# A change to a kernel

A Trainium2 kernel in Tile. Each change is traced through the code before it is run; then its result is given, and at the end why.

## The inputs

From the reference program:

~~~python
D_MODEL = 1024
BATCH = 1
SEQ = 256
DEPTH = 2
DIFF_QK_DIM = 64
DIFF_V_DIM = 2 * DIFF_QK_DIM
N_DIFF_HEADS = (D_MODEL // 2) // DIFF_V_DIM
DIFF_WIDTH = N_DIFF_HEADS * DIFF_V_DIM
SG_GROUP_DIM = 128
N_SG_GROUPS = (D_MODEL // 2) // SG_GROUP_DIM
SG_WIDTH = N_SG_GROUPS * SG_GROUP_DIM
MIX_WIDTH = DIFF_WIDTH + SG_WIDTH
CHUNK = 128
QK_COLS = N_DIFF_HEADS * 2 * DIFF_QK_DIM
IN_COLS = 2 * QK_COLS + DIFF_WIDTH + 2 * SG_WIDTH
ROPE_THETA = 10000.0
Q_BLOCK = 128
N_EXPERT_GROUPS = 4
EXPERTS_PER_GROUP = 8
N_EXPERTS = N_EXPERT_GROUPS * EXPERTS_PER_GROUP
TOP_K_IN_GROUP = 2
D_EXPERT = 512
DEEPNORM_ALPHA = (2.0 * DEPTH) ** 0.25
DEEPNORM_BETA = (8.0 * DEPTH) ** -0.25
LN_EPS = 1e-5
ADA_SCALE = 0.1
kernel_name = "hymba_diffattn_sgmlp_hmoe_deepnorm"
~~~

The reference program's inputs, by name, type and shape:

~~~text
x: float32 [1, 256, 1024]
c: float32 [1, 1024]
w_ada: float32 [2, 1024, 6144]
b_ada: float32 [2, 6144]
w_in: float32 [2, 1024, 2560]
lambda_q1: float32 [2, 64]
lambda_k1: float32 [2, 64]
lambda_q2: float32 [2, 64]
lambda_k2: float32 [2, 64]
subln_g: float32 [2, 128]
sg_ln_g: float32 [2, 4, 128]
sg_ln_b: float32 [2, 4, 128]
w_spatial: float32 [2, 4, 128, 128]
b_spatial: float32 [2, 4, 128]
w_out: float32 [2, 1024, 1024]
ln1_g: float32 [2, 1024]
ln1_b: float32 [2, 1024]
w_group: float32 [2, 1024, 4]
b_group: float32 [2, 4]
w_router: float32 [2, 4, 1024, 8]
b_router: float32 [2, 4, 8]
w_gate: float32 [2, 32, 1024, 512]
w_up: float32 [2, 32, 1024, 512]
w_down: float32 [2, 32, 512, 1024]
ln2_g: float32 [2, 1024]
ln2_b: float32 [2, 1024]
~~~

## The kernel

This version passes the check below. Parts that the changes do not touch are left out, as marked.

~~~python
import math
from contextlib import ExitStack
import concourse.bass as bass
import concourse.tile as tile
from concourse import mybir
from concourse._compat import with_exitstack
F32 = mybir.dt.float32
BF16 = mybir.dt.bfloat16
I32 = mybir.dt.int32
AF = mybir.ActivationFunctionType
ALU = mybir.AluOpType
AX = mybir.AxisListType
PSUM = bass.MemoryType.PSUM
P = 128
# ... lines 15 to 21 left out
def kernel_body(
    ctx: ExitStack,
    tc: tile.TileContext,
    x, c, w_ada, b_ada, w_in, lambda_q1, lambda_k1, lambda_q2, lambda_k2, subln_g,
    sg_ln_g, sg_ln_b, w_spatial, b_spatial, w_out, ln1_g, ln1_b, w_group, b_group,
    w_router, b_router, w_gate, w_up, w_down, ln2_g, ln2_b, rope_cos, rope_sin,
    out,
):
    nc = tc.nc
    V, S, G, T = nc.vector, nc.scalar, nc.gpsimd, nc.tensor
    L = w_in.shape[0]
    D = x.shape[2]
    NT = x.shape[1]
    NTC = NT // P
    KD = D // P
    DE = w_gate.shape[3]
    KF = DE // P
    NE = w_gate.shape[1]
    NG = w_group.shape[2]
    EG = NE // NG
    NQ = NE // 4
    H = 4
    ALPHA = (2.0 * L) ** 0.25
# ... lines 45 to 47 left out
    const = ctx.enter_context(tc.tile_pool(name="const", bufs=1))
    small_pool = ctx.enter_context(tc.tile_pool(name="small", bufs=1))
    TWO = ("mx", "smx", "sgst", "bnst", "mv", "rs", "nm", "attss", "attrs", "adaraw", "cn",
           "rs_vln", "rs_yln", "rs_tln", "rs_vat", "rs_yat", "rs_tat")
    class small:
        @staticmethod
        def tile(shape, dt, tag, name):
            return small_pool.tile(shape, dt, tag=tag, name=name, bufs=2 if tag in TWO else 1)
    rows = ctx.enter_context(tc.tile_pool(name="rows", bufs=1))
    pa = ctx.enter_context(tc.tile_pool(name="pa", bufs=2, space=PSUM))
    py = ctx.enter_context(tc.tile_pool(name="py", bufs=4, space=PSUM))
    pm = ctx.enter_context(tc.tile_pool(name="pm", bufs=2, space=PSUM))
    stream = []
    def add(key, src):
        stream.append((key, src))
    def add_k(keys_srcs, halves=(0, 1)):
# ... lines 64 to 71 stand in the diff
    def add_out(l):
        for hf in (1, 0):
            for h in range(2):
# ... lines 75 to 111 stand in the diff
    held, slot_of, taken = {}, {}, {}
    counts = {}
    pos = {"issued": 0, "done": 0}
    later = []
    def pump(limit=RING):
# ... lines 117 to 123 stand in the diff
                    taken[key[1], e] = nc.values_load(counts[key[1]][0:1, e:e + 1],
                                                      engines=[mybir.EngineType.SP], min_val=0, max_val=NT)
                nc.sync.dma_start(v, src, cond=taken[key[1], e] > 0)
            else:
                nc.sync.dma_start(v, src)
            held[key] = v
            pos["issued"] += 1
# ... lines 131 to 133 left out
    def done(*keys):
        for key in keys:
            held.pop(key)
            free.append(slot_of.pop(key))
            pos["done"] += 1
        pump()
    class Work:
# ... lines 141 to 143 left out
        def tile(self, shape, dt, tag, name, bufs=None):
            return self.pool.tile(shape, dt, tag=tag, name=f"{name}_{self.name}", bufs=bufs or self.sizes.get(tag, 1))
    def front_pool(l):
        return Work(f"front{l}", {"t2": 3, "aT": 2})
# ... lines 148 to 151 left out
    X = const.tile([P, NTC, KD, P], F32, name="X")
    fp = front_pool(0)
    xin = fp.tile([P, NTC, D], F32, tag="hT", name="xin")
    def Xn(tci, half=None):
        v = X[:, tci] if half is None else X[:, tci, :, half * 64:(half + 1) * 64]
        return v.rearrange("t k p -> t p k")
    badac = const.tile([P, L, 6, KD], F32, name="badac")
# ... lines 159 to 161 left out
    for tci in range(NTC):
        nc.sync.dma_start(xin[:, tci, :], x[0, tci * P:(tci + 1) * P, :])
    nc.sync.dma_start(badac, b_ada.rearrange("l (s p k) -> p l s k", s=6, k=KD))
    ident = const.tile([P, P], F32, name="ident")
    G.memset(ident, 0.0)
    G.affine_select(ident, ident, pattern=[[-1, P]], base=0, channel_multiplier=1,
                    compare_op=ALU.not_equal, fill=1.0)
    identb = const.tile([P, P], BF16, name="identb")
    V.tensor_copy(identb, ident)
    maskb = const.tile([P, P], BF16, name="maskb")
    G.memset(maskb, 0.0)
    G.affine_select(maskb, maskb, pattern=[[-1, P]], base=0, channel_multiplier=1,
                    compare_op=ALU.is_ge, fill=-3.0e37)
    onesb = const.tile([P, P], BF16, name="onesb")
    G.memset(onesb, 1.0)
    upper = const.tile([P, P], BF16, name="upper")
    G.memset(upper, 1.0)
    G.affine_select(upper, upper, pattern=[[1, P]], base=0, channel_multiplier=-1,
                    compare_op=ALU.is_gt, fill=0.0)
    iota = const.tile([P, SLOTS], F32, name="iota")
    G.iota(iota, pattern=[[1, SLOTS]], base=-int(OFF), channel_multiplier=0,
           allow_small_or_imprecise_dtypes=True)
    desc = const.tile([P, 8], F32, name="desc")
    G.iota(desc, pattern=[[-1, 8]], base=8, channel_multiplier=0, allow_small_or_imprecise_dtypes=True)
    onec = const.tile([P, 1], F32, name="onec")
# ... lines 187 to 200 left out
        G.affine_select(rws, rws, pattern=[[0, 1]], base=-r, channel_multiplier=1,
                        compare_op=ALU.not_equal, fill=1.0)
    G.affine_select(rws, rws, pattern=[[0, 1]], base=R_ADA - 1, channel_multiplier=-1,
                    compare_op=ALU.is_ge, fill=1.0)
# ... lines 205 to 224 left out
        G.affine_select(wsp, wsp, pattern=[[0, 4], [-1, P]], base=0, channel_multiplier=1,
                        compare_op=ALU.is_ge, fill=0.0)
        ps = pm.tile([P, 4, P], F32, tag="m", name=f"wTps{l}")
# ... lines 228 to 231 left out
    def setup_loads(fp):
# ... lines 233 to 249 left out
        gst = fp.tile([1, 2, 2, L * 64], F32, tag="gr", name="lamst")
# ... lines 251 to 258 left out
        def reorder(l, rg, rr):
            G.tensor_copy(wrs[l][:, :, 0:NG], rg)
            G.tensor_copy(wrs[l][:, :, NG:].rearrange("p k (g e) -> p g k e", g=NG), rr)
        for l in range(L):
            st = fp.tile([P, 3 * P], F32, tag="aT", name=f"rst{l}")
            rg = st[:, 0:KD * NG].rearrange("p (k g) -> p k g", g=NG)
            dma(rg, w_group[l].rearrange("(p k) g -> p k g", k=KD))
            rr = st[:, P:P + KD * NE].rearrange("p (g k e) -> p g k e", g=NG, e=EG)
# ... lines 267 to 269 left out
    def setup_compute():
        lst = stage.pop("lam")
        sm = const.tile([1, 2, L], F32, name="lamsm")
        for i in range(2):
            V.tensor_tensor(lst[i][:, 0, :], lst[i][:, 0, :], lst[i][:, 1, :], op=ALU.mult)
            V.tensor_reduce(sm[:, i, :], lst[i][:, 0, :].rearrange("o (l f) -> o l f", l=L), axis=AX.X, op=ALU.add)
        ex = const.tile([1, 2, L], F32, name="lamex")
        S.activation(ex, sm, AF.Exp)
        lr = const.tile([1, L], F32, name="lamrow")
        V.tensor_tensor(lr, ex[:, 1, :], ex[:, 0, :], op=ALU.subtract)
        for l in range(L):
            V.tensor_scalar_add(lr[:, l:l + 1], lr[:, l:l + 1], -lam_init(l))
        stage["lr"] = lr
    def setup_lambda():
        lr = stage.pop("lr")
        ps = pm.tile([P, 512], F32, tag="m", name="lamps")
        T.matmul(ps[:, 0:L], onec[0:1, :].to_broadcast([1, P]), lr, start=True, stop=True)
        V.tensor_copy(lam, ps[:, 0:L])
    def scale_rows(fp):
        rw = stage["rw"]
        V.tensor_scalar_mul(rw, rw, rws)
        four = fp.tile([NROW, 4, 32], F32, tag="aT", name="four")
        V.tensor_copy(four, ident[0:NROW, 0:32].unsqueeze(1).to_broadcast([NROW, 4, 32]))
        stage["four"] = four
    def split_rows(fp):
        rw, four = stage.pop("rw"), stage.pop("four")
        for c0 in (0, 512):
            sl = slice(c0, c0 + 512)
            ps = pm.tile([P, 512], F32, tag="m", name="rwps")
# ... lines 299 to 301 left out
            r1 = fp.tile([P, 512], F32, tag="t2", name="rwr")
# ... lines 303 to 306 left out
    def spread(ps, r, c0, n, start, stop):
        T.matmul(ps, pick3[:, r:r + 1].to_broadcast([P, ps.shape[0]]), rw3[:, c0:c0 + n], start=start, stop=stop)
    csl = const.tile([P, KD], F32, name="csl")
    S.activation(csl, cT, AF.Silu)
    def cs(k):
        return csl[:, k:k + 1].to_broadcast([P, 32])
    S.preload_act_table_set(LNEXP)
    modc = const.tile([P, L, 4, KD], F32, name="modc")
# ... lines 315 to 332 stand in the diff
        S.copy(r, ps)
        raw = small.tile([P, 2, KD], F32, tag="adaraw", name=f"adaraw{l}_{first}")
        for k0 in (0, 4):
            tp = pm.tile([64, 4, 2, 2, 32], F32, tag="m", name="adaT")
            for k in range(4):
                T.transpose(tp[:, k].rearrange("p w h c -> p (w h c)"), r[:, k0 + k::KD], ident)
            for h in range(2):
# ... lines 340 to 418 stand in the diff
        S.copy(r, ps)
        return r
    def gate_finish(full, r):
        for h in range(2):
            ps2 = pm.tile([P, 512], F32, tag="m", name="gtps")
            T.matmul(ps2, selg[:, h:h + 1].to_broadcast([P, P]), r, start=True, stop=True)
            S.activation(full[:, h * 512:(h + 1) * 512], ps2, AF.Identity, bias=onec)
    def rescale_step(h, r, op):
        ps = pm.tile([P, 512], F32, tag="m", name="rsps")
        spread(ps, r, h * 512, 512, True, True)
        for tci in range(NTC):
            V.tensor_tensor(Xn(tci, h), Xn(tci, h), ps.rearrange("t (p k) -> t p k", k=KD), op=op)
    def rescale(rg, rb):
        for h in range(2):
            rescale_step(h, rg, ALU.mult)
            rescale_step(h, rb, ALU.add)
    def affine_cols(l, sub):
        gc = small.tile([P, KD], F32, tag=f"gc{sub}", name=f"gc{l}_{sub}")
        bc = small.tile([P, KD], F32, tag=f"bc{sub}", name=f"bc{l}_{sub}")
# ... lines 438 to 443 left out
        V.tensor_tensor(bc, b, gc, op=ALU.mult)
        V.tensor_tensor(bc, bc, sh, op=ALU.add)
        V.tensor_tensor(gc, gc, g, op=ALU.mult)
        return gc, bc
    def rstd_of(dst, v, scale, shape, nm, meanwhile=None):
        ve = small.tile(shape, F32, tag="rs_v" + nm, name="rsv")
        V.tensor_scalar(ve, v, scale, EPS, op0=ALU.mult, op1=ALU.add)
        y = small.tile(shape, F32, tag="rs_y" + nm, name="rsy")
        S.activation(y, ve, AF.Ln)
        S.activation(y, y, AF.Exp, scale=-0.5)
        meanwhile = meanwhile or iter(())
        next(meanwhile, None)
        t = small.tile(shape, F32, tag="rs_t" + nm, name="rst")
        if shape[1] == 1:
            V.scalar_tensor_tensor(t, y, ve, y, op0=ALU.mult, op1=ALU.mult)
        else:
            V.tensor_tensor(t, y, y, op=ALU.mult)
            next(meanwhile, None)
            V.tensor_tensor(t, t, ve, op=ALU.mult)
        next(meanwhile, None)
        V.tensor_scalar(t, t, -0.5, 1.5, op0=ALU.mult, op1=ALU.add)
        next(meanwhile, None)
        V.tensor_tensor(dst, y, t, op=ALU.mult)
    def mean_rstd(st):
        mv = small.tile([P, 2], F32, tag="mv", name="mv")
        V.bn_aggr(mv, st)
        rs = small.tile([P, 1], F32, tag="rs", name="rs")
        rstd_of(rs, mv[:, 1:2], 1.0, [P, 1], "ln")
        return mv[:, 0:1], rs
    def normalise(tci):
        st = small.tile([P, 2, 6], F32, tag="bnst", name="bnst")
        flat = X[:, tci].rearrange("t k p -> t (k p)")
        for h in range(2):
            V.bn_stats(st[:, h, :], flat[:, h * 512:(h + 1) * 512])
        mu, rs = mean_rstd(st)
        V.tensor_scalar(flat, flat, mu, rs, op0=ALU.subtract, op1=ALU.mult)
    def normalise_psum(tci, ps, st):
        mu, rs = mean_rstd(st)
        nm = small.tile([P, 1], F32, tag="nm", name="nm")
        V.scalar_tensor_tensor(nm, mu, -1.0, rs, op0=ALU.mult, op1=ALU.mult)
        S.activation(Xn(tci, 1), ps[1].rearrange("t (p k) -> t p k", k=KD), AF.Identity, scale=rs, bias=nm)
        V.tensor_scalar(Xn(tci, 0), ps[0].rearrange("t (p k) -> t p k", k=KD), mu, rs,
                        op0=ALU.subtract, op1=ALU.mult)
    def transpose_X(pool, tag, tci, kk):
        ps = pool.tile([P, 4, P], F32, tag=tag, name="hTps")
        for k in range(4):
            T.transpose(ps[:, k, :], X[:, tci, kk + k, :], ident)
        return ps
    def make_hT(dst_k, gc, bc, tci, early=None):
        for kk in range(0, KD, 4):
            ps = early.pop((tci, kk)) if early else transpose_X(pm, "m", tci, kk)
            for i in range(4):
                k = kk + i
                dst = dst_k(k)[:, tci * P:(tci + 1) * P]
                if kk == 0:
                    V.tensor_scalar(dst, ps[:, i, :], gc[:, k:k + 1], bc[:, k:k + 1], op0=ALU.mult, op1=ALU.add)
                else:
                    S.activation(dst, ps[:, i, :], AF.Identity, scale=gc[:, k:k + 1], bias=bc[:, k:k + 1])
    def mixing(l, fp, y_prev, sts):
        hT = fp.tile([P, KD, NT], F32, tag="hT", name="hT")
        def section(l, s, tci):
            ps = pa.tile([P, 512], F32, tag="a", name=f"sec{l}_{s}_{tci}")
            for k in range(KD):
                T.matmul(ps, hT[:, k, tci * P:(tci + 1) * P], held["in", l, s, k // 4][:, k % 4, :],
                         start=(k == 0), stop=(k == KD - 1))
                if tci == NTC - 1 and k % 4 == 3:
                    done(("in", l, s, k // 4))
# ... lines 511 to 523 stand in the diff
                    gr1 = gate_copy(l, 2, gsum1, fp, "gr")
        if l == 0:
            for tci in range(NTC):
                G.tensor_scalar_mul(X[:, tci], X[:, tci], ALPHA)
        qk = fp.tile([P, 2, H, NT], F32, tag="qk", name="qk")
        rq = {}
        def rope(ps, which, tci):
            pv = ps.rearrange("t (m h f) -> t m h f", h=2, f=32)
            a = fp.tile([P, 8, 2, 32], F32, tag="t2", name="ropea")
            b = fp.tile([P, 8, 2, 32], F32, tag="t2", name="ropeb")
            cb = cos[:, tci, :].unsqueeze(1).to_broadcast([P, 16, 32])
            sb = sin[:, tci, :].unsqueeze(1).to_broadcast([P, 8, 32])
# ... lines 536 to 540 left out
            V.tensor_tensor(a[:, :, 1, :], a[:, :, 1, :], b[:, :, 1, :], op=ALU.add)
            rq[which, tci] = a.rearrange("t m h f -> t (m h f)")
        def qk_T(which, tci):
            a = rq.pop((which, tci))
            ps = pm.tile([P, H, P], F32, tag="m", name="qkTps")
            for h in range(H):
                T.transpose(ps[:, h, :], a[:, h * P:(h + 1) * P], ident)
            S.copy(qk[:, which, :, tci * P:(tci + 1) * P], ps)
# ... lines 549 to 552 left out
        def vs_stats():
            mv = small.tile([P, NTC, 4, 2], F32, tag="sgmv", name="sgmv")
            for tci in range(NTC):
                for g in range(4):
                    st = small.tile([P, 6], F32, tag="sgst", name="sgst")
                    V.bn_stats(st, zv[:, tci, g * P:(g + 1) * P])
                    V.bn_aggr(mv[:, tci, g, :], st)
            rs = small.tile([P, NTC, 4], F32, tag="sgrs", name="sgrs")
# ... lines 561 to 563 left out
        def vs_norm(mv, rs):
# ... lines 565 to 568 left out
            for c0, op in ((0, ALU.mult), (512, ALU.add)):
                ps = pm.tile([P, 512], F32, tag="m", name="sgps")
                spread(ps, R_SG + l, c0, 512, True, True)
# ... lines 572 to 575 left out
        def scores(h):
            s_ps = [py.tile([P, 512], F32, tag="s", name=f"s{h}_{m}") for m in range(2)]
            for qc in range(2):
                c0, c1 = kcols[qc]
# ... lines 580 to 586 left out
            e = fp.tile([P, 2, 3 * P], F32, tag="t2", name=f"e{h}")
            sm = small.tile([P, 2, 2], F32, tag="smx", name="smx")
            for qc in range(2):
                c0, c1 = kcols[qc]
# ... lines 591 to 593 left out
            for qc in range(2):
                c0, c1 = kcols[qc]
# ... lines 596 to 600 left out
            for qc in range(2):
                c0, c1 = kcols[qc]
# ... lines 603 to 607 left out
        def a_T(h):
            e = es.pop(h)
            ps = pm.tile([P, 3, P], F32, tag="m", name="aTps")
            for i in range(3):
                T.transpose(ps[:, i, :], e[:, 0, i * P:(i + 1) * P], ident)
            t = fp.tile([P, 3, P], F32, tag="aT", name=f"aT{h}")
            V.tensor_copy(t, ps)
            aTs[h] = t
        def att(h):
            vh = slice(h * P, (h + 1) * P)
# ... lines 618 to 621 left out
        def att_norm(ov, qc):
            ss = small.tile([P, H], F32, tag="attss", name="attss")
            at = fp.tile([P, H, P], F32, tag="t2", name=f"at{qc}")
            for h in range(H):
                S.activation(at[:, h, :], ov[:, h, :], AF.Square, accum_out=ss[:, h:h + 1])
            rs = small.tile([P, H], F32, tag="attrs", name="attrs")
            rstd_of(rs, ss, 1.0 / P, [P, H], "at")
            V.tensor_tensor(at, ov, rs.unsqueeze(2).to_broadcast([P, H, P]), op=ALU.mult)
            return at
        def att_T(qc, at):
            ps = pm.tile([P, H, P], F32, tag="m", name="attT")
            for h in range(H):
                T.transpose(ps[:, h, :], at[:, h, :], ident)
            V.tensor_scalar(cat[:, :, qc * P:(qc + 1) * P], ps, sublnc[:, l:l + 1], 1.0 - lam_init(l),
                            op0=ALU.mult, op1=ALU.mult)
        def spatial(wT):
            for n in range(NTC):
                ps = py.tile([P, 512], F32, tag="s", name="mix")
# ... lines 640 to 645 left out
        def u_part(g):
            ps = pa.tile([P, 512], F32, tag="a", name=f"u{g}")
            for k in range(KD):
                T.matmul(ps[:, 0:NT], held["in", l, U_, k // 4][:, k % 4, g * P:(g + 1) * P], hT[:, k, :],
                         start=(k == 0), stop=(k == KD - 1))
                if g == 3 and k % 4 == 3:
                    done(("in", l, U_, k // 4))
            S.activation(zu[:, g, :], ps[:, 0:NT], AF.Gelu)
        def rescale_part(i):
            if l == 0:
                return
            h, (r, op) = i // 2, ((R_LN2G, ALU.mult), (R_LN2B, ALU.add))[i % 2]
            ps = pm.tile([P, 512], F32, tag="m", name="rsps")
            spread(ps, r + l - 1, h * 512, 512, True, True)
            row = fp.tile([P, 512], F32, tag="t2", name="rsrow")
# ... lines 661 to 667 stand in the diff
        q1 = section(l, Q_, 1)
        rope(q0, 0, 0)
        qk_T(0, 0)
        rope(q1, 0, 1)
        if l == 0:
            scale_rows(fp)
        k0 = section(l, K_, 0)
        qk_T(0, 1)
        rope(k0, 1, 0)
# ... lines 677 to 679 left out
        fold_on(8)
        if l == 0:
            split_rows(fp)
        vs_part(0)
        qk_T(1, 1)
        vs_part(1)
        fold_on(8)
# ... lines 687 to 693 stand in the diff
        u_part(0)
        wT = spatial_T(l, fp)
        if l == 0:
            setup_compute()
        rescale_part(0)
        u_part(1)
        fold_too(4)
# ... lines 701 to 716 left out
        S.copy(vv[:, 0, :], section(l, V_, 0))
# ... lines 718 to 721 left out
        scores(3)
        S.copy(vv[:, 1, :], section(l, V_, 1))
        fold_too(8)
        ovs = [py.tile([P, 512], F32, tag="s", name=f"att{qc}").rearrange("t (h d) -> t h d", h=H) for qc in range(NTC)]
        cg = fp.tile([P, 2, D], F32, tag="hT", name="cg")
        cat = cg[:, 0, :].rearrange("p (h t) -> p h t", h=H)
        gt1 = cg[:, 1, :]
# ... lines 729 to 735 stand in the diff
        gate_finish(gt1, gr1)
        att(2)
        att(3)
        o_ps = [[], []]
        def wo(tci, h, hf):
            w = held["out", l, h, hf]
            if hf == 1:
                o_ps[tci].append(py.tile([P, 512], F32, tag="s", name=f"wo{tci}{h}"))
            for kk in range(4):
                T.matmul(o_ps[tci][h], (cat, zu)[hf][:, kk, tci * P:(tci + 1) * P], w[:, kk, :],
                         start=(hf == 1 and kk == 0), stop=(hf == 0 and kk == 3))
            if tci == NTC - 1:
                done(("out", l, h, hf))
        ats = [att_norm(ovs[tci], tci) for tci in range(NTC)]
        ovs.clear()
        for tci in range(NTC):
            for h in range(2):
                wo(tci, h, 1)
            att_T(tci, ats[tci])
        ats.clear()
        asum = None
# ... lines 757 to 763 stand in the diff
                residual(tci, h, o_ps[tci][h], gt1, fp)
            normalise(tci)
        return asum
    def residual(tci, h, ps, gt, pool):
        t = pool.tile([P, 512], F32, tag="t2", name="res")
        V.tensor_tensor(t, ps, gt[:, h * 512:(h + 1) * 512], op=ALU.mult)
        xv = Xn(tci, h)
        V.tensor_tensor(xv, xv, t.rearrange("t (p k) -> t p k", k=KD), op=ALU.add)
    def one_hot_max(lg, shape, nm, res):
        red = shape[:-1] + [1]
        n = shape[-1]
        m = small.tile(red, F32, tag="ohm" + nm, name="ohm" + nm)
        oh = small.tile(shape, F32, tag="oh" + nm, name="oh" + nm)
        f = small.tile(red, F32, tag="ohf" + nm, name="ohf" + nm)
        res += [m, oh]
        d = desc[:, 0:n]
        for _ in shape[1:-1]:
            d = d.unsqueeze(1)
        yield V.tensor_reduce(m, lg, axis=AX.X, op=ALU.max)
        yield V.tensor_tensor(oh, lg, m.to_broadcast(shape), op=ALU.is_equal)
        yield V.tensor_tensor(oh, oh, d.to_broadcast(shape), op=ALU.mult)
        yield V.tensor_reduce(f, oh, axis=AX.X, op=ALU.max)
        yield V.tensor_tensor(oh, oh, f.to_broadcast(shape), op=ALU.is_equal)
    def routing(l, wr, asum, fp):
        Xp = fp.tile([P, KD, 3 * NTC * P // 2], F32, tag="Xp", name="Xp")
        parts = Xp.bitcast(BF16).rearrange("t k (a c d) -> t a c k d", a=3, c=NTC)
        rem = []
        lgT = fp.tile([P, NT], F32, tag="sg", name="lgT")
# ... lines 792 to 798 stand in the diff
        G.tensor_tensor(rem[0], X[:, 0], parts[:, 0, 0], op=ALU.subtract)
        S.copy(parts[:, 0, 1], X[:, 1])
        rem.append(fp.tile([P, KD, P], F32, tag="XT", name="rem1"))
        G.tensor_tensor(rem[1], X[:, 1], parts[:, 0, 1], op=ALU.subtract)
        hTs = [fp.tile([P, KD // 2, NT], F32, tag="XT", name=f"hT{i}") for i in range(2)]
        def hk(k):
            return hTs[k // 4][:, k % 4]
        make_hT(hk, gc, bc, 0, early)
        S.copy(parts[:, 1, 0], rem[0])
        G.tensor_tensor(parts[:, 2, 0], rem[0], parts[:, 1, 0], op=ALU.subtract)
        for kk in (0, 4):
            early[1, kk] = transpose_X(py, "s", 1, kk)
        make_hT(hk, gc, bc, 1, early)
        S.copy(parts[:, 1, 1], rem[1])
        G.tensor_tensor(parts[:, 2, 1], rem[1], parts[:, 1, 1], op=ALU.subtract)
        rem.clear()
        NL = NG + NE
        ps = pa.tile([P, 512], F32, tag="a", name="rt")
# ... lines 817 to 820 left out
        V.tensor_copy(lgT[0:NL], ps[0:NL, 0:NT])
        S.copy(lgT[64:64 + NL], ps[64:64 + NL, 0:NT])
        ps2 = pa.tile([P, 512], F32, tag="a", name="rt2")
        lgp = ps2[:, 0:NTC * NL].rearrange("p (c n) -> p c n", c=NTC)
        for tci in range(NTC):
            spread(lgp[:, tci], R_RT, l * NL, NL, True, False)
            T.matmul(lgp[:, tci], lgT[:, tci * P:(tci + 1) * P], fold, start=False, stop=True)
# ... lines 828 to 834 stand in the diff
        le2 = lgbig[:, :, NL:NL + NE].rearrange("p c (g e) -> p c g e", g=NG)
        rg, ra, rb = [], [], []
        both = lgbig[:, :, NL + NE:].rearrange("p c (g e) -> p c g e", g=NG)
        ge = small.tile(sh3, F32, tag="ge", name="ge")
        def experts_of_groups():
            yield from one_hot_max(le, sh4, "a", ra)
            yield V.scalar_tensor_tensor(le2, ra[1], -3.0e38, le, op0=ALU.mult, op1=ALU.add)
            yield from one_hot_max(le2, sh4, "b", rb)
            yield V.tensor_tensor(both, ra[1], rb[1], op=ALU.add)
        def group():
            yield from one_hot_max(gl, sh3, "g", rg)
            yield V.tensor_tensor(ge, gl, rg[0].to_broadcast(sh3), op=ALU.subtract)
        g1 = group()
        for _ in experts_of_groups():
            next(g1, None)
        goh = rg[1]
        S.activation(ge, ge, AF.Exp)
        mk = small.tile(sh4, BF16, tag="mk", name="mk")
        V.tensor_tensor(mk, both, goh.unsqueeze(3).to_broadcast(sh4), op=ALU.mult)
        mkf = mk.rearrange("p c g e -> p c (g e)")
        ps3 = pa.tile([P, 512], F32, tag="a", name="rt3")
        pos_ps = ps3[:, 0:NTC * NE].rearrange("p (c e) -> p c e", e=NE)
# ... lines 857 to 859 left out
        cnt_ps = ps3[:, 128:128 + NE]
        T.matmul(cnt_ps, onesb, mkf[:, 0, :], start=True, stop=False)
        T.matmul(cnt_ps, onesb, mkf[:, 1, :], start=False, stop=True)
        posm = small.tile([P, NTC, NE], F32, tag="posm", name="posm")
        V.scalar_tensor_tensor(posm, mkf, -OFF, pos_ps, op0=ALU.mult, op1=ALU.add)
        def rest(pool):
            dv = small.tile([P, NTC, NG], F32, tag="dv", name="dv")
# ... lines 867 to 869 left out
            gp = small.tile([P, NTC, 1], F32, tag="gp", name="gp")
            V.tensor_reduce(gp, ge, axis=AX.X, op=ALU.add)
            V.reciprocal(gp, gp)
            V.tensor_tensor(goh, goh, gp.to_broadcast(sh3), op=ALU.mult)
            w1 = small.tile(sh3, F32, tag="w1", name="w1")
# ... lines 875 to 878 left out
            comb = small.tile(sh4, F32, tag="comb", name="comb")
            V.tensor_tensor(comb, ra[1], w1.unsqueeze(3).to_broadcast(sh4), op=ALU.mult)
            V.tensor_tensor(rb[1], rb[1], dv.unsqueeze(3).to_broadcast(sh4), op=ALU.mult)
            V.tensor_tensor(comb, comb, rb[1], op=ALU.add)
            combf = comb.rearrange("p c g e -> p c (g e)")
            counts[l] = small.tile([1, NE], I32, tag="cn", name="cn")
            V.tensor_copy(counts[l], cnt_ps[0:1, :])
            ovc = small.tile([P, NTC, NE], F32, tag="ovc", name="ovc")
# ... lines 887 to 895 left out
    def experts(l, gc, bc, Xp, posm, rest, gsum, mp):
# ... lines 897 to 899 left out
            g = mp.tile([P, NTC, 4 * SLOTS], BF16, tag="G", name=f"G{q}")
# ... lines 901 to 913 left out
        def gather(q, js=(0, 1)):
# ... lines 915 to 918 left out
            for kk in range(0, KD, 2):
# ... lines 920 to 925 left out
                for k in (kk, kk + 1):
                    for i, j in enumerate(js):
# ... lines 928 to 931 left out
                        else:
                            S.activation(dst, ps[:, k - kk, i, :], AF.Identity,
                                         scale=gc[:, k:k + 1], bias=bc[:, k:k + 1])
        y = [[py.tile([P, 512], F32, tag="s", name=f"y{tci}{h}") for h in range(2)] for tci in range(NTC)]
        wts, eos = {}, {}
        st = small.tile([P, NTC, 2, 6], F32, tag="bnst2", name="bnst2")
        def proj(i, nm):
            xt = XTs[i]
            ps = pa.tile([P, 512], F32, tag="a", name=f"{nm}{i}")
            for k in range(KD):
                for j in range(2):
                    T.matmul(ps[64 * j:64 * j + 64], xt[:, k, 64 * j:64 * j + 64],
                             held[nm, l, 2 * i + j, k // 4][:, k % 4, :], start=(k == 0), stop=(k == KD - 1))
                if k % 4 == 3:
                    done(*[(nm, l, 2 * i + j, k // 4) for j in range(2)])
            return ps
        def scatter(i, tci, hs=(0, 1)):
            wt, eo = wts[i], eos[i]
            for h in hs:
                T.matmul(y[tci][h], wt[:, tci, :], eo[:, h, :],
                         start=(i == 0), stop=(i == NE // 2 - 1))
        def add_x():
            for tci in range(NTC):
                for h in range(2):
                    T.matmul(y[tci][h], ident, Xn(tci, h), start=False, stop=False)
        def w_T(i):
            w = Ws[i // 2]
            ps = pm.tile([P, NTC, P], F32, tag="m", name="wtps")
            for tci in range(NTC):
                T.transpose(ps[:, tci, :], w[:, tci, (i % 2) * P:(i % 2 + 1) * P], ident)
            t = mp.tile([P, NTC, P], F32, tag="wt", name=f"wt{i}", bufs=1)
            S.copy(t, ps)
            wts[i] = t
        gr = gate_copy(l, 5, gsum, mp)
# ... lines 966 to 968 left out
        gt2 = rows.tile([P, D], F32, tag="row", name=f"gt{l}")
        weights(0)
        for i in range(NE // 2):
            gps = proj(i, "gate")
# ... lines 973 to 976 left out
            last = i == NE // 2 - 1
            if last:
                scatter(i - 1, 0)
                scatter(i - 1, 1)
# ... lines 981 to 983 left out
            V.tensor_tensor(a, sg, ups, op=ALU.mult)
            if i == 0:
                gate_finish(gt2, gr)
                gather(0, (1,))
            if i % 2 == 0 and i // 2 + 1 < NQ:
                selection(i // 2 + 1)
            if 0 < i and not last:
# ... lines 991 to 997 stand in the diff
                if not last:
                    scatter(i - 1, 1)
                wts.pop(i - 1)
                eos.pop(i - 1)
            w_T(i)
            if i % 2 == 1 and i // 2 + 1 < NQ:
# ... lines 1004 to 1026 stand in the diff
                add_x()
                if l + 1 < L:
                    affine[l + 1] = affine_cols(l + 1, 0)
        S.preload_act_table_set(LNEXP)
        for tci in range(NTC):
            scatter(NE // 2 - 1, tci, (1,))
            V.bn_stats(st[:, tci, 1, :], y[tci][1])
        sts = [st[:, tci] for tci in range(NTC)]
        return y, sts, ovc, ci, gt2
    def spill(l, gc, bc, Xp, ovc, ci, gt, y, sts, mp):
        n = nc.values_load(ci[0:1, 0:1], min_val=0, max_val=NT)
        with tc.If(n > SLOTS):
# ... lines 1039 to 1042 left out
            for k in range(KD):
                ps = pa.tile([P, 512], F32, tag="a", name="ovh")
# ... lines 1045 to 1048 left out
                S.activation(Xp[:, k, 0:NT], ps[:, 0:NT], AF.Identity, scale=gc[:, k:k + 1], bias=bc[:, k:k + 1])
            with tc.For_i(0, NE, 1) as e:
                for kk in range(KF):
                    f0 = kk * P
                    wg = mp.tile([P, KD, P], F32, tag="XT", name="ovg", bufs=3)
                    G.dma_start(wg, w_gate[l][bass.ds(e, 1), :, f0:f0 + P].rearrange(
                        "o (p k) f -> p (o k) f", k=KD))
                    wu = mp.tile([P, KD, P], F32, tag="XT", name="ovu", bufs=3)
                    G.dma_start(wu, w_up[l][bass.ds(e, 1), :, f0:f0 + P].rearrange(
                        "o (p k) f -> p (o k) f", k=KD))
                    wd = mp.tile([P, D], F32, tag="eo", name="ovd", bufs=1)
                    G.dma_start(wd, w_down[l][bass.ds(e, 1), f0:f0 + P, :].rearrange("o p f -> p (o f)"))
                    gps = pa.tile([P, 512], F32, tag="a", name="ovgp")
                    ups = pa.tile([P, 512], F32, tag="a", name="ovup")
# ... lines 1063 to 1065 left out
                    aT = mp.tile([P, NT], F32, tag="sg", name="ova", bufs=1)
                    S.activation(aT, gps[:, 0:NT], AF.Silu)
                    V.tensor_tensor(aT, aT, ups[:, 0:NT], op=ALU.mult)
                    for tci in range(NTC):
                        for h in range(2):
                            T.matmul(y[tci][h], aT[:, tci * P:(tci + 1) * P], wd[:, h * 512:(h + 1) * 512],
                                     start=(kk == 0), stop=(kk == KF - 1))
                for tci in range(NTC):
                    for h in range(2):
                        t = mp.tile([P, 512], F32, tag="t2", name="ovt")
# ... lines 1076 to 1078 left out
                        V.tensor_tensor(xv, xv, t.rearrange("t (p k) -> t p k", k=KD), op=ALU.add)
            for tci in range(NTC):
                for h in range(2):
                    T.matmul(y[tci][h], ident, Xn(tci, h), start=True, stop=True)
                    V.bn_stats(sts[tci][:, h, :], y[tci][h])
    y, sts = None, None
    early, affine = {}, {}
    for l in range(L):
        if l == 0:
            copies = setup_loads(fp)
            pump()
            for f in copies:
                f()
# ... lines 1092 to 1098 stand in the diff
            load_spatial(l, fp)
        asum = mixing(l, fp, y, sts)
        fp.stack.close()
        mp = moe_pool(l)
        gc, bc, Xp, posm, rest, gsum = routing(l, wrs[l], asum, mp)
        y, sts, ovc, ci, gt2 = experts(l, gc, bc, Xp, posm, rest, gsum, mp)
        spill(l, gc, bc, Xp, ovc, ci, gt2, y, sts, mp)
        S.preload_act_table_set(LNEXP)
        if l + 1 == L:
            fg = mp.tile([P, D], F32, tag="XT", name="fing", bufs=3)
            fb = []
            for h in range(2):
                ps = pa.tile([P, 512], F32, tag="a", name="fingps")
                spread(ps, R_LN2G + l, h * 512, 512, True, True)
                S.copy(fg[:, h * 512:(h + 1) * 512], ps)
            for h in range(2):
                fb.append(pm.tile([P, 512], F32, tag="m", name="finbps"))
                spread(fb[h], R_LN2B + l, h * 512, 512, True, True)
            mv = small.tile([P, NTC, 2], F32, tag="fmv", name="fmv")
            for tci in range(NTC):
                V.bn_aggr(mv[:, tci, :], sts[tci])
            rs = small.tile([P, NTC], F32, tag="frs", name="frs")
            os = [mp.tile([P, D], F32, tag="XT", name=f"o{tci}", bufs=3) for tci in range(NTC)]
            pieces = [(tci, h, slice(h * 512, (h + 1) * 512)) for tci in range(NTC) for h in range(2)]
            def centre():
                for tci, h, cs in pieces:
                    yield V.scalar_tensor_tensor(os[tci][:, cs], y[tci][h], mv[:, tci, 0:1], fg[:, cs],
# ... lines 1126 to 1128 left out
            for _ in centred:
                pass
            for tci, h, cs in pieces:
                o = os[tci][:, cs]
                V.scalar_tensor_tensor(o, o, rs[:, tci:tci + 1], fb[h], op0=ALU.mult, op1=ALU.add)
                (nc.sync if h else S).dma_start(out[0, tci * P:(tci + 1) * P, cs], o)
        mp.stack.close()
_INS = ['x', 'c', 'w_ada', 'b_ada', 'w_in', 'lambda_q1', 'lambda_k1', 'lambda_q2', 'lambda_k2', 'subln_g',
        'sg_ln_g', 'sg_ln_b', 'w_spatial', 'b_spatial', 'w_out', 'ln1_g', 'ln1_b', 'w_group', 'b_group',
        'w_router', 'b_router', 'w_gate', 'w_up', 'w_down', 'ln2_g', 'ln2_b']
# ... lines 1139 to 1161 left out
    for i, (shape, dtype) in enumerate(_OUTS):
# ... lines 1163 to 1168 left out
~~~

## The check

Each version is built for the chip and then run in the instruction-level simulator with its race detector on. The run must end, and the outputs must be finite and agree with the reference within bounds. A version can fail by a data race, a semaphore race, a deadlock, NaN or inf, wrong values, a read of memory that it has not written, or a refusal by the build. The simulator fills memory that was never written with NaN and refuses most reads of bytes that still belong to an earlier tile. Tile gives a tile its slot at its first write; tiles of one tag take their slots in the order in which the code first writes them, while other ready work may be reordered; a deadlock over slots is found when the kernel is built.

## Change 1, to the kernel above

~~~diff
--- before.py
+++ after.py
@@ -64,8 +64,12 @@
         for hf in halves:
             for key, w in keys_srcs:
                 add(key + (hf,), w.rearrange("(p k) f -> p k f", k=KD)[:, 4 * hf:4 * hf + 4, :])
-    def add_ada(l, qs, halves=(0, 1)):
-        add_k([(("ada", l, q), w_ada[l][:, q * 512:(q + 1) * 512]) for q in qs], halves)
+    ADA_COLS = {"s1": (0, 2048), "g1": (2048, 3072), "s2": (3072, 5120), "g2": (5120, 6144)}
+    def add_ada(l, part, ks):
+        c0, c1 = ADA_COLS[part]
+        n = 2048 // (c1 - c0)
+        for k in ks:
+            add(("ada", l, part, k), w_ada[l].rearrange("(p k) f -> p k f", k=KD)[:, n * k:n * k + n, c0:c1])
     def add_in(l, secs):
         for s in secs:
             add_k([(("in", l, s), w_in[l][:, s * 512:(s + 1) * 512])])
@@ -75,37 +79,39 @@
                 src = (w_out[l][hf * 512:(hf + 1) * 512, h * 512:(h + 1) * 512]
                        .rearrange("(k p) f -> p k f", p=P))
                 add(("out", l, h, hf), src)
+    def down_parts(l, i):
+        if (l, i) == (L - 1, NE // 2 - 1):
+            return [((0, 4), (0, 512)), ((0, 2), (512, 1024)), ((2, 4), (512, 1024))]
+        return [((0, 2), (0, 1024)), ((2, 4), (0, 1024))]
     def add_experts(l):
         for e in range(0, NE, 2):
             for nm, w in (("gate", w_gate), ("up", w_up)):
                 add_k([((nm, l, e + j), w[l, e + j]) for j in (0, 1)])
-            for h in range(2):
-                step = 2 if (l, e, h) == (L - 1, NE - 2, 1) else KF
-                for k0 in range(0, KF, step):
-                    for j in (0, 1):
-                        add(("down", l, e + j, h, k0), w_down[l, e + j][:, h * 512:(h + 1) * 512]
-                            .rearrange("(k p) f -> p k f", p=P)[:, k0:k0 + step, :])
+            for part in down_parts(l, e // 2):
+                ks, cs_ = part
+                for j in (0, 1):
+                    add(("down", l, e + j, part), w_down[l, e + j].rearrange("(p k) f -> p k f", k=KF)
+                        [:, ks[0]:ks[1], cs_[0]:cs_[1]])
     Q_, K_, V_, U_, VS_ = 0, 1, 2, 3, 4
     for l in range(L):
         if l == 0:
-            for q in range(4):
-                add_ada(0, [q])
+            add_ada(0, "s1", range(8))
             add_in(l, [Q_])
         if l > 0:
-            add_ada(l, [4, 5])
+            add_ada(l, "g1", range(4))
             add_in(l, [Q_])
         add_in(l, [K_, VS_])
-        add_ada(l, [6, 7, 8, 9], (0,))
+        add_ada(l, "s2", range(4))
         add_in(l, [U_])
         if l + 1 < L:
-            add_ada(l + 1, [0, 1, 2, 3], (0,))
+            add_ada(l + 1, "s1", range(4))
         add_in(l, [V_])
         if l + 1 < L:
-            add_ada(l, [4, 5])
-            add_ada(l + 1, [0, 1, 2, 3], (1,))
+            add_ada(l, "g1", range(4))
+            add_ada(l + 1, "s1", range(4, 8))
         add_out(l)
-        add_ada(l, [6, 7, 8, 9], (1,))
-        add_ada(l, [10, 11])
+        add_ada(l, "s2", range(4, 8))
+        add_ada(l, "g2", range(4))
         add_experts(l)
     slots = [ring.tile([P, 4 * 512], F32, tag=f"w{i}", name=f"w{i}") for i in range(RING)]
     free = list(range(RING))
@@ -117,7 +123,7 @@
         while pos["issued"] < len(stream) and pos["issued"] - pos["done"] < limit:
             key, src = stream[pos["issued"]]
             slot_of[key] = free.pop(0)
-            v = slots[slot_of[key]].rearrange("p (k f) -> p k f", k=4)[:, 0:src.shape[1], :]
+            v = slots[slot_of[key]].rearrange("p (k f) -> p k f", f=src.shape[2])[:, 0:src.shape[1], :]
             e = key[2] if key[0] in ("gate", "up", "down") else -1
             if e >= UNCOND:
                 if (key[1], e) not in taken:
@@ -315,18 +321,20 @@
     def ada_add(l, first, raw):
         src = 0 if first == 0 else 3
         V.tensor_tensor(modc[:, l, first:first + 2, :], raw, badac[:, l, src:src + 2, :], op=ALU.add)
-    def ada_sum(l, base, folded):
-        ps = pa.tile([P, 512], F32, tag="a", name=f"ada{l}_{base}")
-        for j in range(4):
-            T.matmul(ps[32 * j:32 * j + 32], onec.to_broadcast([P, 32]),
-                     held["ada", l, base, 0][:, j, :], start=True, stop=folded == KD)
-        done(("ada", l, base, 0))
+    def ada_sum(l, part, folded, meanwhile=None):
+        ps = pa.tile([P, 512], F32, tag="a", name=f"ada{l}_{part}")
+        if folded:
+            for j in range(4):
+                T.matmul(ps[32 * j:32 * j + 32], onec.to_broadcast([P, 32]),
+                         held["ada", l, part, 0][:, 0, j * 512:(j + 1) * 512], start=True, stop=folded == KD)
+            done(("ada", l, part, 0))
         for k in range(folded, KD):
             for j in range(4):
-                T.matmul(ps[32 * j:32 * j + 32], cs(k), held["ada", l, base + j, k // 4][:, k % 4, :],
-                         start=False, stop=(k == KD - 1))
-            if k % 4 == 3:
-                done(*[("ada", l, base + j, k // 4) for j in range(4)])
+                T.matmul(ps[32 * j:32 * j + 32], cs(k), held["ada", l, part, k][:, 0, j * 512:(j + 1) * 512],
+                         start=(k == 0), stop=(k == KD - 1))
+            done(("ada", l, part, k))
+            if meanwhile:
+                meanwhile(k)
         return ps
     def ada_cols(l, first, ps, pool):
         r = pool.tile([P, 512], F32, tag="t2", name=f"adar{l}_{first}")
@@ -340,79 +348,48 @@
                 V.tensor_copy(raw[64 * h:64 * h + 64, :, k0:k0 + 4].rearrange("p w k -> p k w"),
                               tp[:, :, :, h, 0])
         ada_add(l, first, raw)
-    def ada_fold(l, base):
-        acc = held["ada", l, base, 0]
-        for j in range(4):
-            w = held["ada", l, base + j, 0]
-            for k in range(4):
-                c1 = csl[:, k:k + 1]
+    def ada_fold(l, part):
+        acc = held["ada", l, part, 0][:, 0, :]
+        for k in range(4):
+            w = held["ada", l, part, k][:, 0, :]
+            for j in range(4):
+                c = slice(j * 512, (j + 1) * 512)
                 if k == 0:
-                    yield V.tensor_scalar_mul(acc[:, j, :], w[:, k, :], c1)
+                    yield V.tensor_scalar_mul(acc[:, c], w[:, c], csl[:, k:k + 1])
                 else:
-                    yield V.scalar_tensor_tensor(acc[:, j, :], w[:, k, :], c1, acc[:, j, :],
+                    yield V.scalar_tensor_tensor(acc[:, c], w[:, c], csl[:, k:k + 1], acc[:, c],
                                                  op0=ALU.mult, op1=ALU.add)
-            if j:
-                done(("ada", l, base + j, 0))
-    def ada_fold_too(l, base, halves):
-        acc = held["ada", l, base, 0]
-        for hf in halves:
+            if k:
+                done(("ada", l, part, k))
+    def ada_fold_too(l, part):
+        acc = held["ada", l, part, 0][:, 0, :]
+        for k in range(KD):
+            w = held["ada", l, part, k][:, 0, :]
             for j in range(4):
-                w = held["ada", l, base + j, hf]
-                for k in range(4):
-                    S.activation(w[:, k, :], w[:, k, :], AF.Identity, scale=csl[:, 4 * hf + k:4 * hf + k + 1])
-                    if k < 3:
-                        yield
-                G.tensor_tensor(w[:, 0:2, :], w[:, 0:2, :], w[:, 2:4, :], op=ALU.add)
-                if hf == 0:
-                    G.tensor_tensor(acc[:, j, :], w[:, 0, :], w[:, 1, :], op=ALU.add)
-                else:
-                    G.tensor_tensor(w[:, 0, :], w[:, 0, :], w[:, 1, :], op=ALU.add)
-                    G.tensor_tensor(acc[:, j, :], acc[:, j, :], w[:, 0, :], op=ALU.add)
-                if hf or j:
-                    done(("ada", l, base + j, hf))
-                yield
-    def ada_cols_first(l, first, base, pool, x_in):
-        raw = small.tile([P, 2, KD], F32, tag="adaraw", name=f"adaraw{l}_{first}")
-        for q in range(4):
-            ps = pa.tile([P, 512], F32, tag="a", name=f"ada{l}_{base}_{q}")
-            for hf in range(2):
-                w = held["ada", l, base + q, hf]
-                for j in range(4):
-                    T.matmul(ps[32 * j:32 * j + 32], cs(4 * hf + j), w[:, j, :],
-                             start=(hf == 0), stop=(hf == 1))
-                done(("ada", l, base + q, hf))
-            r = pool.tile([P, 512], F32, tag="t2", name=f"adar{l}_{first}_{q}")
-            S.copy(r, ps)
-            h = q % 2
-            if q == 2:
-                x_in()
-            for k0 in (0, 4):
-                tp = pm.tile([64, 4, 4, 32], F32, tag="m", name="adaT")
-                for k in range(4):
-                    T.transpose(tp[:, k].rearrange("p j c -> p (j c)"), r[:, k0 + k::KD], ident)
-                V.tensor_reduce(raw[64 * h:64 * h + 64, q // 2, k0:k0 + 4], tp[:, :, :, 0], axis=AX.X, op=ALU.add)
-            if q == 2:
-                for tci in range(NTC):
-                    for kk in (0, 4):
-                        early[tci, kk] = transpose_X(py, "s", tci, kk)
-        ada_add(l, first, raw)
-    def gate_sum(l, base, which, ps=None):
+                c = slice(j * 512, (j + 1) * 512)
+                S.activation(w[:, c], w[:, c], AF.Identity, scale=csl[:, k:k + 1])
+                if j < 3:
+                    yield
+            if k:
+                G.tensor_tensor(acc, acc, w, op=ALU.add)
+                done(("ada", l, part, k))
+            yield
+    def gate_sum(l, part, which, ps=None):
         if ps is None:
-            ps = pa.tile([P, 512], F32, tag="a", name=f"gate{l}_{base}")
+            ps = pa.tile([P, 512], F32, tag="a", name=f"gate{l}_{part}")
             for i in range(2):
                 spread(ps[64 * i:64 * i + 32], R_ADA + 2 * l + which // 3, i * 512, 512, True, False)
             ks = range(0, KD // 2, 2)
         else:
             ks = range(KD // 2, KD, 2)
         for k in ks:
+            w = held["ada", l, part, k // 2]
             for i in range(2):
-                w = held["ada", l, base + i, k // 4]
                 for j in range(2):
                     p0 = 64 * i + 32 * j
-                    T.matmul(ps[p0:p0 + 32], cs(k + j), w[:, (k + j) % 4, :],
+                    T.matmul(ps[p0:p0 + 32], cs(k + j), w[:, j, i * 512:(i + 1) * 512],
                              start=(k == 0 and j == 1), stop=(k == KD - 2))
-            if k % 4 == 2:
-                done(*[("ada", l, base + i, k // 4) for i in range(2)])
+            done(("ada", l, part, k // 2))
         return ps
     def gate_copy(l, which, ps, pool, tag="t2"):
         r = pool.tile([P, 512], F32, tag=tag, name=f"gr{l}_{which}")
@@ -511,13 +488,13 @@
             return ps
         gc, bc = affine.pop(l) if l else affine_cols(l, 0)
         if l > 0:
-            gsum1 = gate_sum(l, 4, 2)
+            gsum1 = gate_sum(l, "g1", 2)
             normalise_psum(0, y_prev[0], sts[0])
         for tci in range(NTC):
             make_hT(lambda k: hT[:, k], gc, bc, tci, early)
             if tci == 0:
                 if l > 0:
-                    gate_sum(l, 4, 2, gsum1)
+                    gate_sum(l, "g1", 2, gsum1)
                     normalise_psum(1, y_prev[1], sts[1])
                 q0 = section(l, Q_, 0)
                 if l > 0:
@@ -661,7 +638,7 @@
             S.copy(row, ps)
             for tci in range(NTC):
                 G.tensor_tensor(Xn(tci, h), Xn(tci, h), row.rearrange("t (p k) -> t p k", k=KD), op=op)
-        folds = ada_fold(l, 6)
+        folds = ada_fold(l, "s2")
         def fold_on(n):
             for _ in range(n):
                 next(folds, None)
@@ -687,7 +664,7 @@
         S.preload_act_table_set(LNEXP)
         mv, rs = vs_stats()
         zu = fp.tile([P, 4, NT], F32, tag="zu", name="zu")
-        folds_too = ada_fold_too(l + 1, 0, (0, 1)) if l + 1 < L else iter(())
+        folds_too = ada_fold_too(l + 1, "s1") if l + 1 < L else iter(())
         def fold_too(n):
             for _ in range(n):
                 next(folds_too, None)
@@ -729,7 +706,7 @@
         att(0)
         att(1)
         if l + 1 < L:
-            gr1 = gate_copy(l, 2, gate_sum(l, 4, 2, gate_sum(l, 4, 2)), fp, "gr")
+            gr1 = gate_copy(l, 2, gate_sum(l, "g1", 2, gate_sum(l, "g1", 2)), fp, "gr")
             fold_too(32)
         a_T(2)
         a_T(3)
@@ -757,7 +734,7 @@
         for tci in range(NTC):
             for h in range(2):
                 if tci == 0 and h == 0 and l + 1 < L:
-                    asum = ada_sum(l + 1, 0, 8)
+                    asum = ada_sum(l + 1, "s1", 8)
                 elif tci == 0 and h == 1 and l + 1 < L:
                     ada_cols(l + 1, 0, asum, fp)
                 wo(tci, h, 0)
@@ -792,7 +769,7 @@
         G.memset(lgT, 0.0)
         for kk in (0, 4):
             early[0, kk] = transpose_X(py, "s", 0, kk)
-        ada_cols(l, 2, ada_sum(l, 6, KD // 2), fp)
+        ada_cols(l, 2, ada_sum(l, "s2", KD // 2), fp)
         gc, bc = affine_cols(l, 1)
         S.copy(parts[:, 0, 0], X[:, 0])
         rem.append(fp.tile([P, KD, P], F32, tag="eo", name="rem0"))
@@ -828,7 +805,7 @@
         lgbig = fp.tile([P, NTC, NL + 2 * NE], F32, tag="wt", name="lgbig")
         lg = lgbig[:, :, 0:NL]
         V.tensor_copy(lg, lgp)
-        gsum = gate_sum(l, 10, 5, gate_sum(l, 10, 5))
+        gsum = gate_sum(l, "g2", 5, gate_sum(l, "g2", 5))
         gl = lg[:, :, 0:NG]
         sh3, sh4 = [P, NTC, NG], [P, NTC, NG, EG]
         le = lg[:, :, NG:].rearrange("p c (g e) -> p c g e", g=NG)
@@ -991,7 +968,7 @@
                 scatter(i - 1, 0)
             ps = pm.tile([P, KF, P], F32, tag="m", name="atps")
             for kk in range(KF):
-                T.transpose(ps[:, kk, :], a[:, kk * P:(kk + 1) * P], ident)
+                T.transpose(ps[:, kk, :], a[:, kk::KF], ident)
             aT = mp.tile([P, KF, P], F32, tag="aT", name=f"eaT{i}", bufs=1)
             V.tensor_copy(aT, ps)
             if i > 0:
@@ -1004,23 +981,25 @@
                 weights(i // 2 + 1)
             eo = mp.tile([P, 2, 512], F32, tag="eo", name=f"eo{i}", bufs=1)
             eos[i] = eo
-            for h in range(2):
-                ps = pm.tile([P, 512], F32, tag="m", name="dps")
-                step = held["down", l, 2 * i, h, 0].shape[1]
-                for kk in range(KF):
-                    k0 = kk - kk % step
-                    for j in range(2):
-                        T.matmul(ps[64 * j:64 * j + 64], aT[:, kk, 64 * j:64 * j + 64],
-                                 held["down", l, 2 * i + j, h, k0][:, kk - k0, :],
-                                 start=(kk == 0), stop=(kk == KF - 1))
-                    if last and h == 1 and kk == 1:
-                        for tci in range(NTC):
-                            scatter(i, tci, (0,))
-                        for tci in range(NTC):
-                            V.bn_stats(st[:, tci, 0, :], y[tci][0])
-                    if (kk + 1) % step == 0:
-                        done(*[("down", l, 2 * i + j, h, k0) for j in range(2)])
-                V.tensor_tensor(eo[:, h, :], ps, gt2[:, h * 512:(h + 1) * 512], op=ALU.mult)
+            dps = [pm.tile([P, 512], F32, tag="m", name="dps") for h in range(2)]
+            for part in down_parts(l, i):
+                ks, cs_ = part
+                for kk in range(*ks):
+                    for h in range(cs_[0] // 512, cs_[1] // 512):
+                        c0 = h * 512 - cs_[0]
+                        for j in range(2):
+                            T.matmul(dps[h][64 * j:64 * j + 64], aT[:, kk, 64 * j:64 * j + 64],
+                                     held["down", l, 2 * i + j, part][:, kk - ks[0], c0:c0 + 512],
+                                     start=(kk == 0), stop=(kk == KF - 1))
+                done(*[("down", l, 2 * i + j, part) for j in range(2)])
+                for h in range(cs_[0] // 512, cs_[1] // 512):
+                    if ks[1] == KF:
+                        V.tensor_tensor(eo[:, h, :], dps[h], gt2[:, h * 512:(h + 1) * 512], op=ALU.mult)
+                if last and part == ((0, 2), (512, 1024)):
+                    for tci in range(NTC):
+                        scatter(i, tci, (0,))
+                    for tci in range(NTC):
+                        V.bn_stats(st[:, tci, 0, :], y[tci][0])
             if i == NE // 2 - 3:
                 rescale(R_LN1G + l, R_LN1B + l)
             if i == NE // 2 - 2:
@@ -1092,7 +1071,14 @@
             def x_in():
                 for tci in range(NTC):
                     (V.tensor_copy if tci else S.copy)(X[:, tci], xin[:, tci].rearrange("t (p k) -> t k p", k=KD))
-            ada_cols_first(0, 0, 0, fp, x_in)
+            def first_X(k):
+                if k == 3:
+                    x_in()
+                elif k == 5:
+                    for tci in range(NTC):
+                        for kk in (0, 4):
+                            early[tci, kk] = transpose_X(py, "s", tci, kk)
+            ada_cols(0, 0, ada_sum(0, "s1", 0, first_X), fp)
             del xin
         else:
             fp = front_pool(l)
~~~

### Trace

**Step 1. Hunks in order.**
- `ADA_COLS`/`add_ada`: keys become ("ada", l, part, k), with row groups over wide columns.
- `down_parts`/`add_experts`: down loads use `(p k) f` rows and part keys.
- Stream order: ada entries are renamed.
- `pump`: the slot view takes `f=src.shape[2]`.
- `ada_sum`, `ada_fold`, `ada_fold_too`, `gate_sum`: new indices. `ada_cols_first` is removed.
- Callers in `mixing` and `routing`: new keys.
- `T.transpose(... a[:, kk::KF] ...)`: strided read of `a`.
- Down projection: two `dps` tiles of tag "m", a loop over parts, and a moved `scatter`/`bn_stats` block.
- Layer 0 front: `first_X`, then `ada_cols(0, 0, ada_sum(...))`.

**Step 2. Ring views.** A slot has 2048 floats.
- s1/s2: n=1, f=2048, view [128,1,2048], source [128,1,2048].
- g1/g2: n=2, f=1024, view [128,2,1024].
- in/out: f=512, four rows.
- down (0,2)x(0,1024): f=1024, two rows. The final layer's (0,2)x(512,1024): f=512, view of 4 cut to `[:, 0:2]`.

All shapes agree. In `pump`, `key[2]` of ("down", l, e+j, part) is still the expert number and `key[1]` the layer.

**Step 3. Do the stream counts move?** s parts stay at 8 entries and g parts at 4. A normal expert pair has 2 parts x 2 = 4 down entries, as before, and the final pair has 3x2 = 6, also as before. `ada_fold` gives 16 yields, with `done` on k=1..3 at each resume, where j=1..3 had it. `ada_fold_too` gives 8x4 = 32 yields, and `fold_too(32)` drains it. Each unit asks for the stream entry at the same position as before, so no key is looked up earlier than it was.

**Step 4. Fold arithmetic.** In `ada_fold`, k=0 writes `acc[:, c]` in place from `w[:, c]`, which is the same range of the same slot. k=1 adds `w*csl[:, 1:2]`, and k=3 is last. `ada_fold_too` scales slot k in four 512-column pieces, then G adds all 2048 columns into `acc`; every operand is in SBUF. `ada_sum` with folded=4 starts the group with the `onec` matmul (stop False), then k=4..7 accumulate with `start=(k == 0)` False and k=7 stops. With folded=8 the first matmul has `stop=folded == KD` True. With folded=0, k=0 starts. Outputs `ps[32*j:32*j+32]` occupy separate quadrants. On trn2 the PSUM page of the Trainium skill says `first_mm` clears one bank across only the quadrants written, so the four open groups of one bank do not clear each other.

**Step 5. `gate_sum`.** First call: k=0 uses held[...,0] rows 0 and 1, and k=2 uses held[...,1]. Second call: k=4 and 6 use entries 2 and 3. Row j of entry k//2 holds row group k+j, which matches `cs(k + j)`. Columns i*512 fit in 1024. The `start` for j=1 at k=0 opens rows 64i+32, and rows 64i were opened by `spread`. The sums match.

**Step 6. Layer 0 front.** `first_X(3)` writes X from `xin`. `first_X(5)` transposes X into four "s" tiles, which fills the four buffers of `py`. Nothing else of tag "s" is needed until `make_hT` pops them. `ada_cols` reads one partition of each 32, and with folded=0 each one carries the full sum over k, so the old reduction over j is not needed. Block 2w+h lands at raw[64h.., w]. Nothing is amiss.

**Step 7. Down row order.** `w_down` row p*4+k sits at [p, k]. `a[:, kk::KF]` has 128 columns, and column p is feature 4p+kk. The contraction pairs p with p for each kk. The spill path loads its own contiguous rows and computes its own `aT`, so it is unaffected.

**Step 8. Two `dps` tiles.** "m" has 2 buffers. Before them come `atps`, read out by `V.tensor_copy(aT, ps)`, and `wtps`, read out by `S.copy(t, ps)`. Both are released without waiting on `dps`. Inside the parts loop nothing else takes "m". Each `eo[:, h, :]` is written when `ks[1] == KF`: both halves at the second normal part, or h=0 at the first and h=1 at the third final-layer part. No slot cycle appears.

**Step 9. Does the moved block still run in each layer?** The removed text was `if last and h == 1 and kk == 1`, with `last = i == NE // 2 - 1` (i=15) and no test on l. The new text is `if last and part == ((0, 2), (512, 1024))`. `down_parts` returns that part only when `(l, i) == (L - 1, NE // 2 - 1)`, that is (1, 15). By hand:
- l=1, i=15: parts ((0,4),(0,512)), ((0,2),(512,1024)), ((2,4),(512,1024)). The second matches; `scatter(15, tci, (0,))` reads `eo[:, 0]`, written after the first part. Good.
- l=0, i=15: parts ((0,2),(0,1024)) and ((2,4),(0,1024)). Neither equals the tested tuple, so the block never runs.

**Step 10. What layer 0 then lacks.** After the loop only `scatter(NE // 2 - 1, tci, (1,))` and `V.bn_stats(st[:, tci, 1, :], y[tci][1])` follow. `y[tci][0]` misses pair 15 and its stopping matmul. `st[:, tci, 0, :]` has no writer on the straight path. `st` is tag "bnst2", one buffer of the `small` pool, first used in layer 0, so no earlier data lies there.

The other writer is `V.bn_stats(sts[tci][:, h, :], y[tci][h])` inside `with tc.If(n > SLOTS)`, which runs only on overflow. The straight path's write of `st[:, tci, 1, :]` already makes the tile look written in the traced program, so a build refusal is less likely.

**Step 11. First reader.** Layer 1 `mixing` calls `normalise_psum(0, y_prev[0], sts[0])`, which reaches `V.bn_aggr(mv, st)` over both halves. Six floats per partition of half 0 were never written, and the simulator has them as NaN. Even if the overflow branch ran, pair 15's contribution to columns 0..511 would be missing.

**Step 12. Weighing.** The ring, fold, gate and row-order changes hold together. The fault is the layer-0 skip of step 9, certain on every schedule when no expert overflows. The unwritten statistics are met at layer 1's first `bn_aggr`, before any output is compared. The forecast is a read of never-written memory; the same fault could be reported as NaN, and wrong values from the lost scatter rank behind it.

Verdict before the run: it reads memory that it has not written, or goes out of bounds (chance of passing: 3 in 100).

### Result

The version read memory that it had not written, or went out of bounds.

~~~text
RuntimeError: Attempt to read data for sbuf tensor bnst2_1202 (id: 163) accessed memory that's partially uninitialized
~~~

## Trying a fix

Steps 9 to 11 found this fault: `bnst2_1202` is `st`, whose half 0 layer 0 leaves unwritten. The repair must run the scatter and `bn_stats` once in each layer, after `eo[:, 0]` exists; entry 1 of `down_parts(l, i)` is that point in both part lists.

~~~diff
--- before.py
+++ after.py
@@ -996,5 +996,5 @@
                     if ks[1] == KF:
                         V.tensor_tensor(eo[:, h, :], dps[h], gt2[:, h * 512:(h + 1) * 512], op=ALU.mult)
-                if last and part == ((0, 2), (512, 1024)):
+                if last and part == down_parts(l, i)[1]:
                     for tci in range(NTC):
                         scatter(i, tci, (0,))
~~~

In layer 0 entry 1 is ((2, 4), (0, 1024)), after which both halves of `eo` are written; in the last layer it stays ((0, 2), (512, 1024)). Each runs the block once, so the half-0 sums close and their statistics exist before `bn_aggr`. No tile or slot is added. What remains is a fault in layer 1 that the stopped run never reached; steps 2 to 8 speak against one. Chance of passing: 93 in 100.

The patched version passed the check.

The run confirms that the statistics and the missing scatter are back and that nothing later fails; the patched version was not run on a chip. It cures the fault and keeps the change. In layer 0 the half-0 scatter now follows all the down matmuls, where the kernel before the change placed it among those of half 1.

## Why change 1 failed

A guard has to hold wherever the work that it guards is needed. The kernel before the change tested `if last and h == 1 and kk == 1`, without the layer, and both layers had that `h` and `kk`. The writer in `spill` gives no cover, as it stands under `tc.If(n > SLOTS)`. On hardware layer 1 would normalise with whatever bytes half 0 of `st` holds, and columns 0 to 511 would lack pair 15's output.

The trace in hindsight. The forecast was right, and by the real cause. Step 9 decided it, enumerating the parts at l=0, i=15; steps 10 and 11 carried it to the reader. A sentence of step 3 is false: "Each unit asks for the stream entry at the same position as before". At k=4 the old `ada_sum` read four entries, `base + j` for j=0..3, and the new one reads one; the old `gate_sum` read two at k=0, the new one reads one. The entry counts 4, 8 and 6, and the claim that no lookup comes earlier, hold. Step 10's remark on a build refusal was a guess, and the run reached the uninitialized read.

To carry over. When work inside a loop is re-keyed to one element of a list that a helper builds, evaluate the helper for every combination of loop indices under which the old condition held, and check that the element appears each time, after the data that the work reads is written.
